# A change to a kernel

A Trainium2 kernel in Tile. Each change is traced through the code before it is run; then its result is given, and at the end why.

## The inputs

From the reference program:

~~~python
D_MODEL = 1024
BATCH = 1
SEQ = 1024
DEPTH = 1
DEC_BATCH = 1
DEC_SEQ = 32
PAST_LEN = 1024
CHUNK = 64
Q_BLOCK = 128
N_HEADS_A = D_MODEL // 256
HEAD_DIM_A = 64
V_DIM_A = 2 * HEAD_DIM_A
QK_WIDTH = N_HEADS_A * 2 * HEAD_DIM_A
WIDTH_A = N_HEADS_A * V_DIM_A
WIDTH_B = D_MODEL - WIDTH_A
A_COLS = 2 * QK_WIDTH + WIDTH_A
IN_COLS = A_COLS + 2 * WIDTH_B
CONV_WIDTH = 31
CONV_PAD = CONV_WIDTH - 1
D_FF = 4 * D_MODEL
N_BUCKETS = 32
MAX_DISTANCE = 128
EPS = 1e-6
NEG_INF = -1e30
kernel_name = 'hymba_diffattn_conformer_stream_step'
_drawn_inputs = setup_inputs
def setup_inputs(seed: int = 0) -> dict:
    key = jax.random.key(seed)
    ks = jax.random.split(key, 24)
    n = jax.random.normal
    f = jnp.float32
    H = N_HEADS_A
    return {
        'x_prompt': n(ks[0], (BATCH, SEQ, D_MODEL), f),
        'x_sample': n(ks[1], (DEC_BATCH, DEC_SEQ, D_MODEL), f),
        'cache_k': n(ks[2], (DEPTH, DEC_BATCH, PAST_LEN, H, 2 * HEAD_DIM_A), f),
        'cache_v': n(ks[3], (DEPTH, DEC_BATCH, PAST_LEN, H, V_DIM_A), f),
        'state_conv': 0.5 * n(ks[4], (DEPTH, DEC_BATCH, CONV_PAD, WIDTH_B), f),
        'rel_bias': 0.5 * n(ks[5], (N_BUCKETS, H), f),
        'ln1_g': 1.0 + 0.05 * n(ks[6], (DEPTH, D_MODEL), f),
        'w_in': n(ks[7], (DEPTH, D_MODEL, IN_COLS), f) * D_MODEL ** -0.5,
        'lambda_q1': 0.1 * n(ks[8], (DEPTH, HEAD_DIM_A), f),
        'lambda_k1': 0.1 * n(ks[9], (DEPTH, HEAD_DIM_A), f),
        'lambda_q2': 0.1 * n(ks[10], (DEPTH, HEAD_DIM_A), f),
        'lambda_k2': 0.1 * n(ks[11], (DEPTH, HEAD_DIM_A), f),
        'subln_g': 1.0 + 0.05 * n(ks[12], (DEPTH, V_DIM_A), f),
        'w_dw': n(ks[13], (DEPTH, CONV_WIDTH, WIDTH_B), f) * CONV_WIDTH ** -0.5,
        'b_dw': 0.02 * n(ks[14], (DEPTH, WIDTH_B), f),
        'conv_ln_g': 1.0 + 0.05 * n(ks[15], (DEPTH, WIDTH_B), f),
        'conv_ln_b': 0.02 * n(ks[16], (DEPTH, WIDTH_B), f),
        'w_out': n(ks[17], (DEPTH, WIDTH_A + WIDTH_B, D_MODEL), f) * (WIDTH_A + WIDTH_B) ** -0.5,
        'ln2_g': 1.0 + 0.05 * n(ks[18], (DEPTH, D_MODEL), f),
        'w_up': n(ks[19], (DEPTH, D_MODEL, D_FF), f) * D_MODEL ** -0.5,
        'w_down': n(ks[20], (DEPTH, D_FF, D_MODEL), f) * D_FF ** -0.5,
        'ln_f_g': 1.0 + 0.05 * n(ks[21], (D_MODEL,), f),
    }
def setup_inputs(seed=0):
    import zlib
    import numpy as np
    out = dict(_drawn_inputs(seed))
    spreads = {}
    factors = {'lambda_k1': 8.0, 'lambda_q2': 8.0, 'b_dw': 4.026, 'conv_ln_b': 7.218}
    for name, (base, spread) in spreads.items():
        noise = np.random.default_rng([zlib.crc32(name.encode()), seed]).standard_normal(out[name].shape)
        drawn = base * np.exp(spread * noise) if base else spread * noise
        out[name] = __import__('jax').numpy.asarray(drawn.astype(out[name].dtype))
    for name, factor in factors.items():
        out[name] = (out[name] * factor).astype(out[name].dtype)
    return out
~~~

## The kernel

This version passes the check below. Parts that the changes do not touch are left out, as marked.

~~~python
from collections import deque
from contextlib import ExitStack
import concourse.bass as bass
import concourse.tile as tile
from concourse import mybir
from concourse._compat import with_exitstack
F32 = mybir.dt.float32
F32R = mybir.dt.float32r
AF = mybir.ActivationFunctionType
ALU = mybir.AluOpType
AX = mybir.AxisListType
P = 128
D = 1024
KC = D // P
NT = 1024
NS = 32
TOK = NT + NS
H = 4
HD = 64
VD = 128
WB = 512
DFF = 4096
CW = 31
PAD = CW - 1
EPS = 1e-6
BIG = 1e30
LAM_INIT = 0.2
GRP = ((0, 384), (384, 384), (768, 288))
TT = [(P * j, P, j // 3, P * (j % 3)) for j in range(8)] + [(NT, NS, 2, 256)]
ORDER, ATT_RATE, CONV_OFF, TAIL_RATE = "a0b1cd23", 4, 3000, 4
OUT_OFF, LN_RATE, LN_AT, TL = 1000, 7, 18, True
C_ID, C_SC, C_M, C_CUT, C_J, C_OH, C_SS, C_END = 0, 128, 192, 194, 0, 128, 512, 640
@with_exitstack
def hybrid_step(ctx: ExitStack, tc: tile.TileContext, t):
    nc = tc.nc
    PS = bass.MemoryType.PSUM
    cp = ctx.enter_context(tc.tile_pool(name="cp", bufs=1))
    act = ctx.enter_context(tc.tile_pool(name="act", bufs=1))
    bigp = ctx.enter_context(tc.tile_pool(name="bigp", bufs=8))
    psS = ctx.enter_context(tc.tile_pool(name="psS", bufs=2, space=PS))
    psM = ctx.enter_context(tc.tile_pool(name="psM", bufs=2, space=PS))
    psT = ctx.enter_context(tc.tile_pool(name="psT", bufs=2, space=PS))
    dram = ctx.enter_context(tc.tile_pool(name="dram", bufs=1, space=bass.MemoryType.DRAM))
    dma = nc.sync.dma_start
    x_p, x_s = t["x_prompt"][0], t["x_sample"][0]
    w_in, w_out = t["w_in"][0], t["w_out"][0]
    w_up, w_down = t["w_up"][0], t["w_down"][0]
    def split(pool, raw, kc, n, eng=None):
        hi = pool.tile([P, kc, n], F32R, tag="whi", name="whi")
        nc.scalar.activation(hi[:], raw, AF.Copy)
        lo = pool.tile([P, kc, n], F32R, tag="wlo", name="wlo")
        (eng or nc.vector).tensor_tensor(lo[:], raw, hi[:].bitcast(F32), ALU.subtract)
        return hi, lo
    def load_block(w, c0, ks=range(KC), eng=None, early=False):
        r = {}
        rp, rt = (tTp, "tT") if early else (rawp, "raw")
        for q in range(0, len(ks), 4):
            kk = ks[q : q + 4]
            n = len(kk)
            raw = rp.tile([P, 4, P], F32, tag=rt, name="raw")
            dma(raw[:, :n], w[P * kk[0] : P * kk[0] + P * n, c0 : c0 + P].rearrange("(c p) n -> p c n", p=P))
            hi, lo = split(wp, raw[:, :n], n, P, eng)
            for c, k in enumerate(kk):
                r[k] = (hi[:, c, :], lo[:, c, :])
        return r
    def load_piece(src):
        kc, n = src.shape[1], src.shape[2]
        raw = wp2.tile([P, kc, n], F32, tag="raw", name="raw", bufs=3)
        dma(raw[:], src)
        return split(wp2, raw[:], kc, n)
    def load_cols(w, c0, n=256, order=(0, 1)):
        r = {}
        for q in order:
            hi, lo = load_piece(w[512 * q : 512 * q + 512, c0 : c0 + n].rearrange("(c p) n -> p c n", p=P))
            for c in range(4):
                r[4 * q + c] = (hi[:, c, :], lo[:, c, :])
        return r
    def products(out, w, ks, cols, xh, xl, k_outer=False):
        seq = [(a, b, k) for a, b in ((0, xh), (0, xl), (1, xh)) for k in ks]
        if k_outer:
            seq.sort(key=lambda e: ks.index(e[2]))
        for i, (a, b, k) in enumerate(seq):
            nc.tensor.matmul(out, w[k][a][:, cols], b[k], start=i == 0, stop=i == len(seq) - 1)
    def out_psum():
        a = psS.tile([P, 2, 512], F32, tag="S", name="pa")
        b = psM.tile([P, 512], F32, tag="mm", name="pb")
        views = [a[:, 0, 0:384], a[:, 1, 0:384], b[:, 0:288]]
        return a[:, :, 0:384], b[:, 0:288], views
    bg = deque()
    def later(fn, off):
        p = tc.cur_priority
        tc.cur_priority = p + off
        fn()
        tc.cur_priority = p
    def tick(n):
        for _ in range(n):
            if bg:
                bg.popleft()()
    cst = cp.tile([P, C_CUT], F32, tag="cst", name="cst")
    mhalf = cp.tile([P, 4], F32, tag="mhalf", name="mhalf")
    ones = cp.tile([P, 1], F32, tag="ones", name="ones")
    nc.gpsimd.memset(mhalf[:], -0.5)
    nc.gpsimd.memset(ones[:], 1.0)
    ident = cst[:, C_ID : C_ID + P]
    def act_tiles(nm):
        hi = [act.tile([P, KC, w], F32R, tag=f"ah{g}", name=f"{nm}h{g}") for g, (_, w) in enumerate(GRP)]
        lo = [act.tile([P, KC, w], F32R, tag=f"al{g}", name=f"{nm}l{g}") for g, (_, w) in enumerate(GRP)]
        return hi, lo
    x2 = [None] * KC
    ph1 = ExitStack()
    accp = ph1.enter_context(tc.tile_pool(name="accp", bufs=4))
    up_ = ph1.enter_context(tc.tile_pool(name="up", bufs=2))
    d0p = ph1.enter_context(tc.tile_pool(name="d0p", bufs=1))
    stp = ph1.enter_context(tc.tile_pool(name="stp", bufs=2))
    ldp = ph1.enter_context(tc.tile_pool(name="ldp", bufs=2))
    tTp = ph1.enter_context(tc.tile_pool(name="tTp", bufs=2))
    rawp = ph1.enter_context(tc.tile_pool(name="rawp", bufs=2))
    wp = ph1.enter_context(tc.tile_pool(name="wp", bufs=4))
    w2 = ph1.enter_context(tc.tile_pool(name="w2", bufs=4))
    w4 = ph1.enter_context(tc.tile_pool(name="w4", bufs=5))
    vp = ph1.enter_context(tc.tile_pool(name="vp", bufs=2))
    sm = ph1.enter_context(tc.tile_pool(name="sm", bufs=4))
    def small_params():
        cs2 = tTp.tile([P, C_END], F32, tag="tT", name="cs2")
        dma(cs2[:], t["cst2"])
        rows = tTp.tile([P, 640], F32, tag="tT", name="rows")
        dma(rows[0:4, 0:P], t["b_dw"].rearrange("o (r p) -> (o r) p", p=P))
# ... lines 128 to 130 left out
        dma(rows[20:21, 0:P], t["subln_g"])
        dma(rows[0:CW, P : P + WB], t["w_dw"][0])
        st = ldp.tile([P, WB], F32, tag="ld", name="st")
        dma(st[0:PAD, :], t["state_conv"][0, 0])
        ps = psT.tile([P, 512], F32, tag="tp", name="pprm")
        nc.tensor.transpose(ps[:, 0:21], rows[0:21, 0:P], ident[0:21, 0:21])
        for c in range(4):
            nc.tensor.transpose(ps[:, 32 + 32 * c : 63 + 32 * c], rows[0:CW, P + P * c : 2 * P + P * c], ident[0:CW, 0:CW])
            nc.tensor.transpose(ps[:, 160 + 32 * c : 190 + 32 * c], st[0:PAD, P * c : P * c + P], ident[0:PAD, 0:PAD])
        pcol = cp.tile([P, 21], F32, tag="pcol", name="pcol")
        nc.vector.tensor_copy(pcol[:], ps[:, 0:21])
        nc.vector.tensor_scalar(pcol[:, 4:12], ps[:, 4:12], 0.5, None, ALU.mult)
        nc.vector.tensor_scalar(pcol[:, 20:21], ps[:, 20:21], 1.0 - LAM_INIT, None, ALU.mult)
        wdw = cp.tile([P, 4, 48], F32, tag="wdw", name="wdw")
        wt = ps[:, 32:160].rearrange("p (c k) -> p c k", c=4)
        nc.vector.tensor_scalar(wdw[:, :, 16:32], wt[:, :, 0:31:2], 0.5, None, ALU.mult)
        nc.vector.tensor_scalar(wdw[:, :, 32:47], wt[:, :, 1:31:2], 0.5, None, ALU.mult)
        nc.vector.tensor_tensor(wdw[:, :, 0:15], wdw[:, :, 16:31], wdw[:, :, 32:47], ALU.add)
        nc.vector.tensor_copy(wdw[:, :, 15:16], wdw[:, :, 31:32])
        st2 = cp.tile([P, 4, 32], F32, tag="st2", name="st2")
        nc.vector.tensor_scalar(
            st2[:, :, 0:PAD], ps[:, 160:288].rearrange("p (c k) -> p c k", c=4)[:, :, 0:PAD], 2.0, None, ALU.mult
        )
        lq = w2.tile([P, 4, HD], F32, tag="w2", name="lq")
        for i, nm in enumerate(("lambda_q1", "lambda_k1", "lambda_q2", "lambda_k2")):
            dma(lq[:, i, :], t[nm].broadcast_to([P, HD]))
        ld = sm.tile([P, 4], F32, tag="ld", name="ld", bufs=1)
# ... lines 158 to 162 left out
        neglam = cp.tile([P, 2], F32, tag="neglam", name="neglam")
        nc.vector.tensor_scalar(ld[:, 0:1], ld[:, 2:3], LAM_INIT, None, ALU.add)
        nc.vector.tensor_tensor(neglam[:, 0:1], ld[:, 3:4], ld[:, 0:1], ALU.subtract)
        nc.vector.scalar_tensor_tensor(
            neglam[:, 1:2], cst[:, C_M + 1 : C_M + 2], neglam[:, 0:1], cst[:, C_M : C_M + 1], ALU.mult, ALU.add
        )
        rb = sm.tile([32, H], F32, tag="rb", name="rb", bufs=1)
        dma(rb[:], t["rel_bias"])
        pb = psT.tile([P, 512], F32, tag="tp", name="pbv")
        nc.tensor.matmul(pb[0:H, 0:384], rb[:], cs2[0:32, C_OH : C_OH + 384], start=True, stop=True)
        bv = w2.tile([H, 384], F32, tag="w2", name="bv")
        nc.vector.tensor_copy(bv[:], pb[0:H, 0:384])
        bvd = dram.tile([H, 384], F32, tag="bvd", name="bvd")
        dma(bvd[:], bv[:])
        hk = w4.tile([P, H, 256], F32, tag="w4", name="hk")
        hs = w2.tile([64, 2, 160], F32, tag="w2", name="hs")
# ... lines 179 to 184 left out
        nbd = dram.tile([H, P, 256], F32, tag="nbd", name="nbd")
        for h2 in range(2):
            pn = psT.tile([P, 512], F32, tag="tp", name="pn")
            nc.tensor.matmul(
                pn[:], cs2[:, C_J : C_J + P], hk[:, 2 * h2 : 2 * h2 + 2, :].rearrange("p h k -> p (h k)"),
                start=True, stop=True,
            )
            nb = w2.tile([P, 2, 256], F32, tag="w2", name="nb")
# ... lines 193 to 195 left out
        pn = psT.tile([P, 512], F32, tag="tp", name="pn2")
        nc.tensor.matmul(
            pn[:, 0:320], cs2[0:64, C_SS : C_SS + P], hs[:].rearrange("p h k -> p (h k)"), start=True, stop=True
        )
        sb = w2.tile([P, 2, 160], F32, tag="w2", name="sb")
        nc.vector.tensor_copy(sb[:].rearrange("p h k -> p (h k)"), pn[:, 0:320])
        sbd = dram.tile([P, 2, 160], F32, tag="sbd", name="sbd")
        dma(sbd[:], sb[:])
        return pcol, wdw, st2, neglam, nbd, sbd
    hTh, hTl = act_tiles("hT")
    hx = [([hTh[g][:, k, :] for k in range(KC)], [hTl[g][:, k, :] for k in range(KC)]) for g in range(3)]
    xts = {}
    def x_load(j):
        c0, n, g, gc = TT[j]
        xts[j] = w4.tile([P, D], F32, tag="w4", name="xt")
        dma(xts[j][:n], x_p[c0 : c0 + n] if n == P else x_s)
    def x_tile(j):
        c0, n, g, gc = TT[j]
        xt = xts[j]
        xn = accp.tile([P, D], F32, tag="acc", name="xn")
        ss = sm.tile([P, 1], F32, tag="ss", name="ss")
        nc.scalar.activation(xn[:n], xt[:n], AF.Square, accum_out=ss[:n])
        rs = sm.tile([P, 1], F32, tag="rs", name="rs")
        nc.vector.tensor_scalar(rs[:n], ss[:n], 1.0 / D, EPS, ALU.mult, ALU.add)
        nc.gpsimd.tensor_tensor(rs[:n], rs[:n], mhalf[:n, 0:1], ALU.pow)
        nc.vector.scalar_tensor_tensor(xn[:n], xt[:n], rs[:n], g1b[:n], ALU.mult, ALU.mult)
        ps = psS.tile([P, 8, P], F32, tag="S", name="pst")
        for k in range(KC):
            nc.tensor.transpose(ps[:, k, :n], xn[:n, P * k : P * k + P], ident[:n, :n])
        nc.scalar.activation(hTh[g][:, :, gc : gc + n], ps[:, :, :n], AF.Copy)
        nc.vector.tensor_tensor(
            hTl[g][:, :, gc : gc + n], ps[:, :, :n], hTh[g][:, :, gc : gc + n].bitcast(F32), ALU.subtract
        )
    acc = [None] * 4
    u2s = [None] * 4
    tT = {}
    kq = {}
    Vh, kns, qbs = {}, {}, {}
    vn = {}
    nbs = {}
    def dense(w, kind, ix, g):
        c0, n = GRP[g]
        pt = psM.tile([P, 512], F32, tag="mm", name="pm")
        ps = pt[:, 0:n]
        products(ps, w, range(KC), slice(0, P), *hx[g])
        if kind == "b":
            if g == 0:
                u2s[ix] = up_.tile([P, 1116], F32, tag="u2", name="u2")
            u2 = u2s[ix]
            m = min(n, NT - c0)
            nc.scalar.activation(u2[:, PAD + c0 : PAD + c0 + m], ps[:, 0:m], AF.Tanh, scale=0.5)
            if m < n:
                nc.scalar.activation(u2[:, 1084:1116], ps[:, m:n], AF.Tanh, scale=0.5)
        elif kind == "a":
            u2 = u2s[ix]
            m = min(n, NT - c0)
            us = u2[:, PAD + c0 : PAD + c0 + m]
            nc.vector.scalar_tensor_tensor(us, us, 1.0, ps[:, 0:m], ALU.add, ALU.mult)
            if m < n:
                us = u2[:, 1084:1116]
                nc.vector.scalar_tensor_tensor(us, us, 1.0, ps[:, m:n], ALU.add, ALU.mult)
        elif kind == "q":
            if g == 0:
                kq["q", ix] = kq_tiles()
                qbs[ix] = vp.tile([P, 2, NS], F32, tag="qb", name="qb", bufs=3)
                nc.gpsimd.memset(qbs[ix][:], 0.0)
            hi, lo = kq["q", ix]
            m = min(n, NT - c0)
            nc.scalar.activation(hi[:, c0 : c0 + m], ps[:, 0:m], AF.Copy, scale=-0.125)
            nc.vector.scalar_tensor_tensor(
                lo[:, c0 : c0 + m], ps[:, 0:m], -0.125, hi[:, c0 : c0 + m].bitcast(F32), ALU.mult, ALU.subtract
            )
            if m < n:
                for h2 in range(2):
                    r = slice(HD * h2, HD * h2 + HD)
                    nc.scalar.activation(qbs[ix][r, h2, :], ps[r, m:n], AF.Copy, scale=-0.125)
        else:
            if g == 0:
                tT[kind, ix] = tTp.tile([P, TOK], F32, tag="tT", name="tT")
            nc.scalar.activation(tT[kind, ix][:, c0 : c0 + n], ps, AF.Copy)
    def natural(src, ps, half):
        for s in range(4):
            c0 = 512 * half + P * s
            nc.tensor.transpose(ps[:, P * s : P * s + P], src[:, c0 : c0 + P], ident)
    def kq_tiles():
        return [bigp.tile([P, TOK], F32R, tag="big", name=nm) for nm in ("kqh", "kql")]
    def kq_split(src):
        hi, lo = kq_tiles()
        nc.scalar.activation(hi[:, 0:NT], src[:, 0:NT], AF.Copy)
        nc.vector.tensor_tensor(lo[:, 0:NT], src[:, 0:NT], hi[:, 0:NT].bitcast(F32), ALU.subtract)
        return hi, lo
    def dense_end(kind, ix):
        if kind == "a":
            u2 = u2s[ix]
            nc.gpsimd.memset(u2[:, 0:PAD], 0.0)
            nc.vector.tensor_copy(u2[:, 1054:1084], st2[:, ix, 0:PAD])
            ps = psM.tile([P, 512], F32, tag="mm", name="pco")
            nc.tensor.transpose(ps[0:PAD, 0:P], u2[:, 1024:1054], ident)
            nc.tensor.transpose(ps[0:PAD, P : 2 * P], u2[:, 1086:1116], ident)
            co = stp.tile([32, 256], F32, tag="st", name="co")
            nc.scalar.activation(co[0:PAD, :], ps[0:PAD, 0 : 2 * P], AF.Copy, scale=0.5)
            dma(t["o_conv_prompt"][0, 0, :, P * ix : P * ix + P], co[0:PAD, 0:P])
            dma(t["o_conv_sample"][0, 0, :, P * ix : P * ix + P], co[0:PAD, P : 2 * P])
            for j in range(49):
                later(lambda: conv_step(ix, j), CONV_OFF)
            if ix == 3:
                for g in range(3):
                    for j in range(3 * g, 3 * g + 3):
                        bg.append(lambda j=j: ln_tile(j))
                    for cb in range(4):
                        bg.append(lambda g=g, cb=cb: ln_back(g, cb))
        elif kind == "k":
            kT = tT.pop(("k", ix))
            kq["k", ix] = kq_split(kT)
            kns[ix] = vp.tile([P, NS], F32, tag="kns", name="kns", bufs=3)
            nc.vector.tensor_copy(kns[ix][:], kT[:, NT:TOK])
            for half in range(2):
                ps = psM.tile([P, 512], F32, tag="mm", name="pk")
                natural(kT, ps, half)
                st = stp.tile([P, 4, P], F32, tag="st", name="stk")
                nc.scalar.activation(st[:].rearrange("p j d -> p (j d)"), ps[:], AF.Copy)
                dma(
                    t["o_k_prompt"][0, 0, 512 * half : 512 * half + 512, ix, :].rearrange("(j p) d -> p j d", p=P),
                    st[:],
                )
            ps = psM.tile([P, 512], F32, tag="mm", name="pk2")
            nc.tensor.transpose(ps[0:NS, 0:P], kT[:, NT:TOK], ident)
            st = stp.tile([P, P], F32, tag="st", name="stk2")
            nc.scalar.activation(st[0:NS, 0:P], ps[0:NS, 0:P], AF.Copy)
            dma(t["o_k_sample"][0, 0, :, ix, :], st[0:NS, 0:P])
        elif kind == "v":
            vT = tT.pop(("v", ix))
            nbs[ix] = vp.tile([P, 256], F32, tag="nb", name="nb")
            dma(nbs[ix][:], nbd[ix])
            Vh[ix] = vp.tile([P, 8, P], F32, tag="V", name="V")
            for half in range(2):
                ps = psM.tile([P, 512], F32, tag="mm", name="pv")
                natural(vT, ps, half)
                nc.scalar.activation(Vh[ix][:, 4 * half : 4 * half + 4, :], ps[:].rearrange("p (j d) -> p j d", j=4), AF.Copy)
            ps = psM.tile([P, 512], F32, tag="mm", name="pv2")
            nc.tensor.transpose(ps[0:NS, 0:P], vT[:, NT:TOK], ident)
            vn[ix] = vp.tile([NS, P], F32, tag="vn", name="vn")
            nc.scalar.activation(vn[ix][:], ps[0:NS, 0:P], AF.Copy)
            dma(t["o_v_prompt"][0, 0, :, ix, :].rearrange("(j p) d -> p j d", p=P), Vh[ix][:])
            dma(t["o_v_sample"][0, 0, :, ix, :], vn[ix][:])
    NY, NE = 543, 558
    d0s = {}
    def conv_step(cb, j):
        u0, u1 = u2s[cb][:, 0:1116:2], u2s[cb][:, 1:1116:2]
        if j == 0:
            acc[cb] = accp.tile([P, 1088], F32, tag="acc", name="acc")
        y0, y1 = acc[cb][:, 0:1086:2], acc[cb][:, 1:1086:2]
        wt = wdw[:, cb, :]
        if j == 0:
            nc.vector.tensor_scalar(y1, u1[:, 0:NY], wt[:, 0:1], pcol[:, cb : cb + 1], ALU.mult, ALU.add)
        elif j < 16:
            nc.vector.scalar_tensor_tensor(y1, u1[:, j : j + NY], wt[:, j : j + 1], y1, ALU.mult, ALU.add)
        elif j == 16:
            d0s[cb] = d0p.tile([P, NE], F32, tag="d0", name="d0")
            nc.vector.tensor_tensor(d0s[cb][:], u0, u1, ALU.subtract)
        elif j < 33:
            i = j - 17
            nc.vector.scalar_tensor_tensor(
                y0, d0s[cb][:, i : i + NY], wt[:, 16 + i : 17 + i], y1 if i == 0 else y0, ALU.mult, ALU.add
            )
        elif j == 33:
            nc.vector.tensor_tensor(u1[:, 0 : NE - 1], u0[:, 1:NE], u1[:, 0 : NE - 1], ALU.subtract)
        else:
            i = j - 34
            nc.vector.scalar_tensor_tensor(
                y1, u1[:, i : i + NY], wt[:, 32 + i : 33 + i], y1, ALU.mult, ALU.add
            )
    yn = {}
    def ln_tile(j):
        c0, n, g, gc = TT[j]
        a0 = c0 if n == P else 1054
        ps = psM.tile([P, 512], F32, tag="mm", name="pln")
        for cb in (3, 2, 1, 0):
            nc.tensor.transpose(ps[:n, P * cb : P * cb + P], acc[cb][:, a0 : a0 + n], ident)
        if j % 2 == 0:
            yn[j // 2] = up_.tile([P, 2, WB], F32, tag="u2", name="yn")
        y = yn[j // 2][:, j % 2, :]
        nc.scalar.activation(y[:n], ps[:n], AF.Copy)
        st = sm.tile([P, 6], F32, tag="st6", name="st6")
        nc.vector.bn_stats(st[:n], y[:n])
        mv = sm.tile([P, 2], F32, tag="mv", name="mv")
        nc.vector.bn_aggr(mv[:n], st[:n])
        rs = sm.tile([P, 2], F32, tag="rsl", name="rsl")
        nc.vector.tensor_scalar(rs[:n, 0:1], mv[:n, 1:2], EPS, None, ALU.add)
        nc.gpsimd.tensor_tensor(rs[:n, 0:1], rs[:n, 0:1], mhalf[:n, 0:1], ALU.pow)
        nc.vector.scalar_tensor_tensor(rs[:n, 1:2], mv[:n, 0:1], -1.0, rs[:n, 0:1], ALU.mult, ALU.mult)
        nc.scalar.activation(y[:n], y[:n], AF.Identity, scale=rs[:n, 0:1], bias=rs[:n, 1:2])
    def ln_back(g, cb):
        c0, w = GRP[g]
        ps = psM.tile([P, 512], F32, tag="mm", name="plb")
        for j in range(3 * g, 3 * g + 3):
            _, n, _, gc = TT[j]
            nc.tensor.transpose(ps[:, gc : gc + n], yn[j // 2][:n, j % 2, P * cb : P * cb + P], ident[:n, :n])
        th = stp.tile([P, 384], F32, tag="st", name="thc")
        gs, bs = pcol[:, 4 + cb : 5 + cb], pcol[:, 8 + cb : 9 + cb]
        nc.scalar.activation(th[:, :w], ps[:, :w], AF.Tanh, scale=gs, bias=bs)
        z2 = acc[cb][:, c0 : c0 + w]
        nc.scalar.activation(z2, ps[:, :w], AF.Identity, scale=gs, bias=bs)
        nc.vector.scalar_tensor_tensor(z2, th[:, :w], 1.0, z2, ALU.add, ALU.mult)
    def to_cat(kc, g, src, c, n):
        hi, lo = cath[g][:, kc, c : c + n], catl[g][:, kc, c : c + n]
        nc.scalar.activation(hi, src, AF.Copy)
        nc.vector.tensor_tensor(lo, src, hi.bitcast(F32), ALU.subtract)
    spilled = {}
    pend = []
    ascr = dram.tile([P, 2, H, TOK], F32, tag="ascr", name="ascr")
    def att_scores(h, i, s0):
# ... lines 408 to 411 left out
        mn = sm.tile([P, 4], F32, tag="mn", name="mn")
        s1 = sm.tile([P, 2], F32, tag="s1", name="s1")
        if i < 4:
            st = psS.tile([P, 2, 512], F32, tag="S", name="ps")
            sc = [st[:, m, 0:nk] for m in range(2)]
        else:
            sc = [psS.tile([P, 1024], F32, tag="S", name="ps")[:, 0:nk] for m in range(2)]
        (kh, kl), (qh, ql) = kq["k", h], kq["q", h]
        for c0 in range(0, nk, 512):
            c1 = min(nk, c0 + 512)
            for n, (a, b) in enumerate(((qh, kh), (qh, kl), (ql, kh))):
                for m in range(2):
                    r = slice(HD * m, HD * m + HD)
                    nc.tensor.matmul(
                        sc[m][:, c0:c1], a[r, P * i : P * i + P], b[r, c0:c1], start=n == 0, stop=n == 2
# ... lines 427 to 430 left out
        for m in range(2):
            if far and i >= 4:
                nc.vector.tensor_reduce(mn[:, m : m + 1], sc[m][:, 0:far], AX.X, ALU.min)
            nc.vector.tensor_tensor_reduce(
                sc[m][:, far:nk], sc[m][:, far:nk], nbv, 1.0, mn[:, m : m + 1] if far else 3e38, ALU.add, ALU.min,
                mn[:, 2 + m : 3 + m],
            )
            if i >= 4 or m == 0:
                pt = w4.tile([P, 1024], F32, tag="w4", name="p")
            p = pt if i >= 4 else pt[:, 512 * m : 512 * m + 512]
            nc.scalar.activation(
                p[:, 0:nk], sc[m], AF.Exp, bias=mn[:, 2 + m : 3 + m], scale=-1.0,
                accum_out=s0 if m == 0 else s1[:, 0:1],
            )
            pm.append(p)
# ... lines 446 to 449 left out
    def att_values(h, i, a, o, ss):
        nb_ = i + 1
        aT = w4.tile([P, 1024], F32, tag="w4", name="aT") if i >= 4 else w2.tile([P, 512], F32, tag="w2", name="aT")
        for j0 in range(0, nb_, 4):
            j1 = min(nb_, j0 + 4)
            ps = psT.tile([P, 512], F32, tag="tp", name="pat")
            for j in range(j0, j1):
                nc.tensor.transpose(ps[:, P * (j - j0) : P * (j - j0) + P], a[:, P * j : P * j + P], ident)
            nc.scalar.activation(aT[:, P * j0 : P * j1], ps[:, 0 : P * (j1 - j0)], AF.Copy)
        po = psT.tile([P, P], F32, tag="tp", name="po")
# ... lines 460 to 463 left out
    def sub_norm(h, g, o, ss, n, nb_, s0, gc):
        rs = sm.tile([P, 3], F32, tag="rsq" if s0 is not None else "rss", name="rsq", bufs=2)
        if s0 is None:
            nc.vector.tensor_scalar(rs[:n, :nb_], ss[:n, :nb_], 1.0 / VD, EPS, ALU.mult, ALU.add)
        else:
            nc.vector.scalar_tensor_tensor(rs[:, :nb_], s0[:, :nb_], EPS, s0[:, :nb_], ALU.mult, ALU.mult)
            nc.vector.scalar_tensor_tensor(rs[:, :nb_], ss[:, :nb_], 1.0 / VD, rs[:, :nb_], ALU.mult, ALU.add)
        nc.gpsimd.tensor_tensor(rs[:n, :nb_], rs[:n, :nb_], mhalf[:n, :nb_], ALU.pow)
        nc.vector.tensor_tensor(
            o[:n, :nb_, :], o[:n, :nb_, :], rs[:n, :nb_].unsqueeze(2).to_broadcast([n, nb_, P]), ALU.mult
        )
        return lambda: sub_norm_out(h, g, o, n, nb_, s0, gc)
    def sub_norm_out(h, g, o, n, nb_, s0, gc):
        ps = psT.tile([P, 512], F32, tag="tp", name="pot")
# ... lines 478 to 483 left out
        for hc, sl, c, m in parts:
            if cath[0] is None:
                hi = w2.tile([P, 384], F32R, tag="w2", name="ahi")[:, 0:m]
                lo = w2.tile([P, 384], F32R, tag="w2", name="alo")[:, 0:m]
# ... lines 488 to 518 left out
    def sample_scores(pr, half, hh):
        ck = t["cache_k"][0, 0]
        if half == 0 and hh == 0:
            ssc[pr] = w4.tile([P, TOK], F32, tag="w4", name="psm")
        if True:
            h = 2 * pr + hh
            kn = ldp.tile([P, 4, P], F32, tag="ld", name="kn")
            dma(kn[:], ck[512 * half : 512 * half + 512, h, :].rearrange("(j p) d -> p j d", p=P))
            pk = psT.tile([P, 512], F32, tag="tp", name="pkc")
            for s in range(4):
                nc.tensor.transpose(pk[:, P * s : P * s + P], kn[:, s, :], ident)
            kc = w2.tile([P, 512], F32, tag="w2", name="kc")
            nc.scalar.activation(kc[:], pk[:], AF.Copy)
            r = slice(64 * hh, 64 * hh + 64)
            ps = psT.tile([P, 512], F32, tag="tp", name="pss")
            nc.tensor.matmul(ps[r, :], qbs[h][:].rearrange("p m q -> p (m q)"), kc[:], start=True, stop=True)
            nc.scalar.activation(ssc[pr][r, 512 * half : 512 * half + 512], ps[r, :], AF.Copy)
    sat = {}
    def sample_softmax(pr):
        p = ssc.pop(pr)
        pn = psT.tile([P, 512], F32, tag="tp", name="psn")
# ... lines 540 to 543 left out
        sb = ldp.tile([P, 160], F32, tag="ld", name="sb")
        dma(sb[:], sbd[:, pr, :])
        mn = sm.tile([P, 1], F32, tag="mns", name="mns", bufs=1)
# ... lines 547 to 549 left out
        s = sm.tile([P, 4], F32, tag="ssm", name="ssm", bufs=1)
        nc.scalar.activation(p[:], p[:], AF.Exp, bias=mn[:, 0:1], scale=-1.0, accum_out=s[:, 0:1])
        nc.vector.reciprocal(s[:, 3:4], s[:, 0:1])
        misc = w2.tile([P, 384], F32, tag="w2", name="misc")
# ... lines 554 to 556 left out
    def sample_combine(pr):
        p, misc, cf = sat[pr]
        pt = psT.tile([P, 512], F32, tag="tp", name="pst2")
        for j in range(8):
            nc.tensor.matmul(pt[:, 64 * j : 64 * j + 64], p[:, P * j : P * j + P], cf, start=True, stop=True)
        aT = w2.tile([P, 512], F32, tag="w2", name="aTs")
        nc.scalar.activation(aT[:], pt[:], AF.Copy)
        sat[pr] = aT, misc
        pt2 = psT.tile([P, 512], F32, tag="tp", name="pst3")
        nc.tensor.matmul(pt2[0:NS, 0:64], p[:, 1024:TOK], cf, start=True, stop=True)
        nc.scalar.activation(misc[0:NS, 64:128], pt2[0:NS, 0:64], AF.Copy)
    sss = {}
    def sample_values(pr, hh):
# ... lines 570 to 573 left out
        if hh == 0:
            sss[pr] = sm.tile([P, 3], F32, tag="sss", name="sss", bufs=1)
        ss = sss[pr]
        if True:
            h = 2 * pr + hh
            po = psT.tile([P, P], F32, tag="tp", name="pso")
            for half in range(2):
                vc = ldp.tile([P, 4, P], F32, tag="ld", name="vc")
                dma(vc[:], cv[512 * half : 512 * half + 512, h, :].rearrange("(j p) d -> p j d", p=P))
                for s_ in range(4):
                    j = 4 * half + s_
                    nc.tensor.matmul(
                        po[0:NS, :], aT[:, 64 * j + 32 * hh : 64 * j + 32 * hh + 32], vc[:, s_, :],
                        start=j == 0, stop=False,
                    )
            nc.tensor.matmul(
                po[0:NS, :], aTn[:, 32 * hh : 32 * hh + 32], vn[h][:], start=False, stop=True
            )
            nc.scalar.activation(o[0:NS, hh, :], po[0:NS, :], AF.Square, accum_out=ss[0:NS, hh : hh + 1])
            nc.scalar.activation(o[0:NS, hh, :], po[0:NS, :], AF.Copy)
        if hh == 1:
            pend.append(sub_norm(2 * pr, 2, o, ss, NS, 2, None, 256))
    xs4 = [None]
    def resid(ob):
        x2[ob] = bigp.tile([P, TOK], F32, tag="big", name="x2")
        xt = tTp.tile([P, 8, P], F32, tag="tT", name="xr")
        cs = slice(P * ob, P * ob + P)
        dma(xt[:], x_p[:, cs].rearrange("(j p) d -> p j d", p=P))
        if ob % 4 == 0:
            xs4[0] = d0p.tile([NS, WB], F32, tag="d0", name="xr2")
            dma(xs4[0][:], x_s[:, P * ob : P * ob + WB])
        xt2 = xs4[0][:, P * (ob % 4) : P * (ob % 4) + P]
        for g, (c0, w) in enumerate(GRP):
            ps = psM.tile([P, 512], F32, tag="mm", name="pxr")
            for j in range(3 * g, 3 * g + 3):
                _, n, _, gc = TT[j]
                nc.tensor.transpose(ps[:, gc : gc + n], xt[:, j, :] if n == P else xt2, ident[:n, :n])
            nc.scalar.activation(x2[ob][:, c0 : c0 + w], ps[:, :w], AF.Copy)
    att, smp = deque(), deque()
    s0s, os_ = {}, {}
    cur = {}
    def scores(h, i):
        g = i // 3
        if i % 3 == 0:
            s0s[h, g] = sm.tile([P, 3], F32, tag="s0", name="s0")
        cur[h, i] = att_scores(h, i, s0s[h, g][:, i % 3 : i % 3 + 1])
    def unit(h, i):
        if i == 0:
            scores(h, 0)
        if i < 7:
            scores(h, i + 1)
        g = i // 3
        if i % 3 == 0:
            os_[h, g] = (
                w2.tile([P, 3, P], F32, tag="w2", name="o"), sm.tile([P, 3], F32, tag="ssq", name="ssq")
            )
        o, ss = os_[h, g]
        att_values(h, i, cur.pop((h, i)), o[:, i % 3, :], ss[:, i % 3 : i % 3 + 1])
        flush()
        if i in (2, 5, 7):
            pend.append(sub_norm(h, g, o, ss, P, i % 3 + 1, s0s[h, g], 0))
    def flush():
        while pend:
            pend.pop(0)()
    def att_tick(n):
        for _ in range(n):
            if att:
                att.popleft()()
            if smp:
                smp.popleft()()
# ... lines 644 to 646 left out
    blocks = []
    for c in ORDER:
        blocks += kvq(int(c)) if c.isdigit() else glu("abcd".index(c))
    cath, catl = [None] * 3, [None] * 3
    x_load(0)
    dma(cst[:], t["cst"])
    g1b = accp.tile([P, D], F32, tag="acc", name="g1b")
    dma(g1b[:], t["ln1_g"].broadcast_to([P, D]))
    x_load(1)
    x_load(2)
    ws = [load_block(w_in, blocks[0][0], eng=nc.gpsimd)]
    x_tile(0)
    x_tile(1)
    x_tile(2)
    ws.append(load_block(w_in, blocks[1][0], eng=nc.gpsimd, early=True))
    for g in range(3):
        if g < 2:
# ... lines 664 to 670 left out
    for n in range(2):
        dense_end(blocks[n][1], blocks[n][2])
    nw = load_block(w_in, blocks[2][0], eng=nc.gpsimd)
    quota = 0.0
    for n in range(2, len(blocks)):
        _, kind, ix = blocks[n]
        w = nw
        if n + 1 < len(blocks):
            nw = load_block(w_in, blocks[n + 1][0], eng=nc.gpsimd)
        quota = min(quota + ATT_RATE, len(att) + 0.99)
        att_tick(int(quota))
        quota -= int(quota)
        for g in range(3):
            dense(w, kind, ix, g)
        dense_end(kind, ix)
        if kind == "v":
            us = [lambda h=ix, i=i: unit(h, i) for i in range(8)]
            att.extend(us)
            if ix % 2:
                pr = ix // 2
                smp.append(lambda pr=pr: sample_softmax(pr))
                smp.append(lambda pr=pr: sample_combine(pr))
                for hh in range(2):
                    smp.append(lambda pr=pr, hh=hh: sample_values(pr, hh))
        if kind == "q" and ix % 2:
            for half in range(2):
                for hh in range(2):
                    smp.append(lambda pr=ix // 2, half=half, hh=hh: sample_scores(pr, half, hh))
        if n >= LN_AT:
            tick(LN_RATE)
    cath, catl = act_tiles("cat")
    cx = [([cath[g][:, k, :] for k in range(KC)], [catl[g][:, k, :] for k in range(KC)]) for g in range(3)]
    for g, (c0, w) in enumerate(GRP):
        for cb in range(4):
            bg.append(lambda cb=cb, g=g, c0=c0, w=w: to_cat(4 + cb, g, acc[cb][:, c0 : c0 + w], 0, w))
    def out_part(ob, w, ks, k_outer=True):
        for g, (c0, n) in enumerate(GRP):
            pt = psM.tile([P, 512], F32, tag="mm", name="pm")
            products(pt[:, 0:n], w, ks, slice(0, P), *cx[g], k_outer=k_outer)
            xs = x2[ob][:, c0 : c0 + n]
            nc.vector.tensor_tensor(xs, pt[:, 0:n], xs, ALU.add)
    while len(att) > 7:
        att_tick(1)
        tick(TAIL_RATE)
    flush()
    from_scratch()
    PARTS = [0, 1], [4, 5, 6, 7], [2, 3]
    def part(i, ob):
        if i == 0:
            resid(ob)
        out_part(ob, load_block(w_out, P * ob, PARTS[i]), PARTS[i])
    for ob in range(4):
        later(lambda: part(0, ob), OUT_OFF)
    filled = False
    while att or smp:
        att_tick(1)
        tick(TAIL_RATE)
        if not bg and not filled:
            filled = True
            for ob in range(4):
                later(lambda: part(1, ob), OUT_OFF)
    flush()
    assert filled
    for ob in range(4):
        part(2, ob)
    ALL = [4, 5, 6, 7, 0, 1, 2, 3]
    for ob in (4, 5):
        resid(ob)
        out_part(ob, load_block(w_out, P * ob, ALL), ALL, False)
    for ob in (6, 7):
        resid(ob)
    ph1.close()
    ph2 = ExitStack()
    tp2 = ph2.enter_context(tc.tile_pool(name="tp2", bufs=2, reuse_waits="tile"))
    wp2 = ph2.enter_context(tc.tile_pool(name="wp2", bufs=4, reuse_waits="tile"))
    fp = ph2.enter_context(tc.tile_pool(name="fp", bufs=4, reuse_waits="tile"))
    ssacc = tp2.tile([P, TOK], F32, tag="r", name="ssacc")
    lnfb = tp2.tile([P, D], F32, tag="lnfb", name="lnfb", bufs=1)
    dma(lnfb[:], t["ln_f_g"].unsqueeze(0).broadcast_to([P, D]))
    korder = [4, 5, 6, 7, 0, 1, 2, 3]
    def square_sum(ob, g):
        c0, w = GRP[g]
        xs = x2[ob][:, c0 : c0 + w]
        if ob == 0:
            nc.scalar.activation(ssacc[:, c0 : c0 + w], xs, AF.Square)
        else:
            sq = tp2.tile([P, 384], F32, tag="hf", name="sq2")
            nc.scalar.activation(sq[:, :w], xs, AF.Square)
            nc.vector.tensor_tensor(ssacc[:, c0 : c0 + w], ssacc[:, c0 : c0 + w], sq[:, :w], ALU.add)
    def wout_evict(ob, g, ps):
        c0, w = GRP[g]
        xs = x2[ob][:, c0 : c0 + w]
        nc.vector.tensor_tensor(xs, ps, xs, ALU.add)
        square_sum(ob, g)
    h2h, h2l = [None] * 3, [None] * 3
    def norm2(g):
        c0, w = GRP[g]
        ps = psT.tile([P, 512], F32, tag="tp", name="pn2")
        for b in range(3):
            n = min(P, w - P * b)
            nc.tensor.matmul(ps[:n, b : b + 1], ssacc[:, c0 + P * b : c0 + P * b + n], ones[:], start=True, stop=True)
        rs = tp2.tile([P, 4], F32, tag="rs2", name="rs2")
        for sl, n in ((slice(0, 3), P),) if w == 384 else ((slice(0, 2), P), (slice(2, 3), NS)):
            nc.vector.tensor_scalar(rs[:n, sl], ps[:n, sl], 1.0 / D, EPS, ALU.mult, ALU.add)
            nc.gpsimd.tensor_tensor(rs[:n, sl], rs[:n, sl], mhalf[:n, sl], ALU.pow)
        pr = psT.tile([P, 512], F32, tag="tp", name="prs")
        for b in range(3):
            n = min(P, w - P * b)
            nc.tensor.matmul(
                pr[:, P * b : P * b + n], rs[:n, b : b + 1].to_broadcast([n, P]), ident[:n, :n], start=True, stop=True
            )
        h2h[g] = act.tile([P, KC, w], F32R, tag=f"ah{g}", name=f"h2h{g}")
        h2l[g] = act.tile([P, KC, w], F32R, tag=f"al{g}", name=f"h2l{g}")
        for k in range(KC):
            hf = tp2.tile([P, 384], F32, tag="hf", name="hf")
            nc.vector.scalar_tensor_tensor(
                hf[:, :w], x2[k][:, c0 : c0 + w], pcol[:, 12 + k : 13 + k], pr[:, :w], ALU.mult, ALU.mult
            )
            nc.scalar.activation(h2h[g][:, k, :], hf[:, :w], AF.Copy)
            nc.vector.tensor_tensor(h2l[g][:, k, :], hf[:, :w], h2h[g][:, k, :].bitcast(F32), ALU.subtract)
    for g in range(3):
        for ob in range(6):
            square_sum(ob, g)
    wl = load_cols(w_out, 768, order=(1, 0))
    wu = None
    for g in range(3):
        for ob in (6, 7):
            ps = psM.tile([P, 512], F32, tag="mm", name="pw")
            v = ps[:, 0 : GRP[g][1]]
            products(v, wl, korder, slice(P * (ob % 2), P * (ob % 2) + P), *cx[g])
            wout_evict(ob, g, v)
        norm2(g)
    hx2 = [([h2h[g][:, k, :] for k in range(KC)], [h2l[g][:, k, :] for k in range(KC)]) for g in range(3)]
    NFG = DFF // 256
    def load_down(fg):
        r = {}
        for half in range(2):
            hi, lo = load_piece(
                w_down[256 * fg : 256 * fg + 256, 512 * half : 512 * half + 512].rearrange("(c p) n -> p c n", p=P)
            )
            for db in range(4):
                r[4 * half + db] = {
                    c: (hi[:, c, P * db : P * db + P], lo[:, c, P * db : P * db + P]) for c in range(2)
                }
        return r
    def up(fg, w):
        fh, fl = [], []
        if fg == 0:
            pre = [out_psum() for cc in range(2)]
            for g in range(3):
                for cc in range(2):
                    products(pre[cc][2][g], w, range(KC), slice(P * cc, P * cc + P), *hx2[g])
        for cc in range(2):
            a, b, v = pre[cc] if fg == 0 else out_psum()
            for g in range(3) if fg else ():
                products(v[g], w, range(KC), slice(P * cc, P * cc + P), *hx2[g])
            r = tp2.tile([P, TOK], F32, tag="r", name="r")
            nc.scalar.activation(r[:, 0:768].rearrange("p (b n) -> p b n", b=2), a, AF.Relu)
            nc.scalar.activation(r[:, 768:TOK], b, AF.Relu)
            nc.vector.tensor_tensor(r[:], r[:], r[:], ALU.mult)
            hi = fp.tile([P, TOK], F32R, tag="fh", name="fh")
            lo = fp.tile([P, TOK], F32R, tag="fl", name="fl")
# ... lines 833 to 836 left out
        return [([f[:, c0 : c0 + n] for f in fh], [f[:, c0 : c0 + n] for f in fl]) for c0, n in GRP]
    full = slice(0, P)
    def down(fg, w, fx):
        for db in range(8):
            a, b, v = out_psum()
            for g in range(3):
                products(v[g], w[db], range(2), full, *fx[g])
            xs = x2[db][:, 0:768].rearrange("p (b n) -> p b n", b=2)
            nc.vector.tensor_tensor(xs, a, xs, ALU.add)
            nc.vector.tensor_tensor(x2[db][:, 768:TOK], b, x2[db][:, 768:TOK], ALU.add)
    wu = load_cols(w_up, 0)
    fx = up(0, wu)
    wd = load_down(0)
    for fg in range(1, NFG):
        wu = load_cols(w_up, 256 * fg)
        fxn = up(fg, wu)
        wdn = load_down(fg)
        down(fg - 1, wd, fx)
        fx, wd = fxn, wdn
    def final(j):
        c0, n, g, gc = TT[j]
        ps = psS.tile([P, 8, P], F32, tag="S", name="pf")
        for k in range(KC):
            nc.tensor.transpose(ps[:n, k, :], x2[k][:, c0 : c0 + n], ident)
        pf = ps[:n].rearrange("p k d -> p (k d)")
        y = tp2.tile([P, TOK], F32, tag="r", name="y")
        ss = tp2.tile([P, 1], F32, tag="ssf", name="ssf")
# ... lines 864 to 868 left out
    for g in range(3):
        c0, wd_ = GRP[g]
        for db in range(8):
            ps = psM.tile([P, 512], F32, tag="mm", name="pd")
# ... lines 873 to 878 left out
_INS = ["x_prompt", "x_sample", "cache_k", "cache_v", "state_conv", "rel_bias", "ln1_g", "w_in",
        "lambda_q1", "lambda_k1", "lambda_q2", "lambda_k2", "subln_g", "w_dw", "b_dw", "conv_ln_g",
        "conv_ln_b", "w_out", "ln2_g", "w_up", "w_down", "ln_f_g"]
_OUTS = [
# ... lines 883 to 886 left out
def _bucket(rel):
    n = abs(rel)
    if n < 8:
        b = n
    else:
        b = 8 + sum(n >= s for s in (12, 16, 23, 32, 46, 64, 91))
    return b + (16 if rel > 0 else 0)
# ... lines 894 to 910 left out
def kernel(**inputs):
# ... lines 912 to 918 left out
    for name in _INS:
        a = _np.ascontiguousarray(inputs[name])
        arrays[f"in_{name}"] = a
        t[name] = nc.dram_tensor(f"in_{name}", a.shape, _mybir.dt.from_np(a.dtype), kind="ExternalInput").ap()
    for name, a in _constants().items():
        arrays[f"in_{name}"] = a
        t[name] = nc.dram_tensor(f"in_{name}", a.shape, F32, kind="ExternalInput").ap()
    for name, shape in _OUTS:
        t[name] = nc.dram_tensor(name, shape, F32, kind="ExternalOutput").ap()
# ... lines 928 to 932 left out
~~~

## The check

Each version is built for the chip and then run in the instruction-level simulator with its race detector on. The run must end, and the outputs must be finite and agree with the reference within bounds. A version can fail by a data race, a semaphore race, a deadlock, NaN or inf, wrong values, a read of memory that it has not written, or a refusal by the build. The simulator fills memory that was never written with NaN and refuses most reads of bytes that still belong to an earlier tile. Tile gives a tile its slot at its first write; tiles of one tag take their slots in the order in which the code first writes them, while other ready work may be reordered; a deadlock over slots is found when the kernel is built. The race detector takes semaphore waits and drains, with what follows from them, as order. Queue order serves between TensorE's matmuls and transposes, except in the row-tile case below; on another engine it does not order a compute instruction's write after an earlier compute instruction's read, whatever the distance. It also counts as data races, when nothing orders them, two engines on one PSUM bank and 32-partition quadrant, reads included; two matmuls from different row tiles of one tiling mode into one bank and quadrant; and two Pool instructions in which different Q7 cores both read or both write the same 16 partitions, the cores being counted from each operand's start partition. A wait on an engine's compute instruction covers its earlier compute instructions. Most reads of SBUF or PSUM bytes last written under another tensor's name are refused, padding included.

## Change 1, to the kernel above

~~~diff
--- before.py
+++ after.py
@@ -27,7 +27,7 @@
 LAM_INIT = 0.2
 GRP = ((0, 384), (384, 384), (768, 288))
 TT = [(P * j, P, j // 3, P * (j % 3)) for j in range(8)] + [(NT, NS, 2, 256)]
-ORDER, ATT_RATE, CONV_OFF, TAIL_RATE = "a0b1cd23", 4, 3000, 4
+ORDER, ATT_RATE, CONV_OFF, TAIL_RATE = "a0b1cd23", 3, 3000, 3
 OUT_OFF, LN_RATE, LN_AT, TL = 1000, 7, 18, True
 C_ID, C_SC, C_M, C_CUT, C_J, C_OH, C_SS, C_END = 0, 128, 192, 194, 0, 128, 512, 640
 @with_exitstack
@@ -108,17 +108,17 @@
         return hi, lo
     x2 = [None] * KC
     ph1 = ExitStack()
-    accp = ph1.enter_context(tc.tile_pool(name="accp", bufs=4))
+    accp = ph1.enter_context(tc.tile_pool(name="accp", bufs=1))
     up_ = ph1.enter_context(tc.tile_pool(name="up", bufs=2))
+    w4 = ph1.enter_context(tc.tile_pool(name="w4", bufs=5))
+    w2 = ph1.enter_context(tc.tile_pool(name="w2", bufs=4))
+    vp = ph1.enter_context(tc.tile_pool(name="vp", bufs=2))
+    ldp = ph1.enter_context(tc.tile_pool(name="ldp", bufs=2))
+    stp = ph1.enter_context(tc.tile_pool(name="stp", bufs=2))
     d0p = ph1.enter_context(tc.tile_pool(name="d0p", bufs=1))
-    stp = ph1.enter_context(tc.tile_pool(name="stp", bufs=2))
-    ldp = ph1.enter_context(tc.tile_pool(name="ldp", bufs=2))
     tTp = ph1.enter_context(tc.tile_pool(name="tTp", bufs=2))
     rawp = ph1.enter_context(tc.tile_pool(name="rawp", bufs=2))
     wp = ph1.enter_context(tc.tile_pool(name="wp", bufs=4))
-    w2 = ph1.enter_context(tc.tile_pool(name="w2", bufs=4))
-    w4 = ph1.enter_context(tc.tile_pool(name="w4", bufs=5))
-    vp = ph1.enter_context(tc.tile_pool(name="vp", bufs=2))
     sm = ph1.enter_context(tc.tile_pool(name="sm", bufs=4))
     def small_params():
         cs2 = tTp.tile([P, C_END], F32, tag="tT", name="cs2")
@@ -226,7 +226,6 @@
         nc.vector.tensor_tensor(
             hTl[g][:, :, gc : gc + n], ps[:, :, :n], hTh[g][:, :, gc : gc + n].bitcast(F32), ALU.subtract
         )
-    acc = [None] * 4
     u2s = [None] * 4
     tT = {}
     kq = {}
@@ -342,8 +341,6 @@
     d0s = {}
     def conv_step(cb, j):
         u0, u1 = u2s[cb][:, 0:1116:2], u2s[cb][:, 1:1116:2]
-        if j == 0:
-            acc[cb] = accp.tile([P, 1088], F32, tag="acc", name="acc")
         y0, y1 = acc[cb][:, 0:1086:2], acc[cb][:, 1:1086:2]
         wt = wdw[:, cb, :]
         if j == 0:
@@ -369,12 +366,11 @@
     def ln_tile(j):
         c0, n, g, gc = TT[j]
         a0 = c0 if n == P else 1054
-        ps = psM.tile([P, 512], F32, tag="mm", name="pln")
+        ps = psM.tile([P, 4, P], F32, tag="mm", name="pln")
         for cb in (3, 2, 1, 0):
-            nc.tensor.transpose(ps[:n, P * cb : P * cb + P], acc[cb][:, a0 : a0 + n], ident)
-        if j % 2 == 0:
-            yn[j // 2] = up_.tile([P, 2, WB], F32, tag="u2", name="yn")
-        y = yn[j // 2][:, j % 2, :]
+            nc.tensor.transpose(ps[:n, cb, :], acc[cb][:, a0 : a0 + n], ident)
+        yn[j] = ac[:, :, c0 : c0 + P] if n == P else up_.tile([P, 4, P], F32, tag="u2", name="yn")
+        y = yn[j]
         nc.scalar.activation(y[:n], ps[:n], AF.Copy)
         st = sm.tile([P, 6], F32, tag="st6", name="st6")
         nc.vector.bn_stats(st[:n], y[:n])
@@ -390,7 +386,7 @@
         ps = psM.tile([P, 512], F32, tag="mm", name="plb")
         for j in range(3 * g, 3 * g + 3):
             _, n, _, gc = TT[j]
-            nc.tensor.transpose(ps[:, gc : gc + n], yn[j // 2][:n, j % 2, P * cb : P * cb + P], ident[:n, :n])
+            nc.tensor.transpose(ps[:, gc : gc + n], yn[j][:n, cb, :], ident[:n, :n])
         th = stp.tile([P, 384], F32, tag="st", name="thc")
         gs, bs = pcol[:, 4 + cb : 5 + cb], pcol[:, 8 + cb : 9 + cb]
         nc.scalar.activation(th[:, :w], ps[:, :w], AF.Tanh, scale=gs, bias=bs)
@@ -650,7 +646,9 @@
     cath, catl = [None] * 3, [None] * 3
     x_load(0)
     dma(cst[:], t["cst"])
-    g1b = accp.tile([P, D], F32, tag="acc", name="g1b")
+    ac = accp.tile([P, 4, 1088], F32, tag="acc", name="ac")
+    acc = [ac[:, cb, :] for cb in range(4)]
+    g1b = ac[:, 3, 0:D]
     dma(g1b[:], t["ln1_g"].broadcast_to([P, D]))
     x_load(1)
     x_load(2)
@@ -733,11 +731,7 @@
     assert filled
     for ob in range(4):
         part(2, ob)
-    ALL = [4, 5, 6, 7, 0, 1, 2, 3]
-    for ob in (4, 5):
-        resid(ob)
-        out_part(ob, load_block(w_out, P * ob, ALL), ALL, False)
-    for ob in (6, 7):
+    for ob in range(4, KC):
         resid(ob)
     ph1.close()
     ph2 = ExitStack()
@@ -754,7 +748,7 @@
         if ob == 0:
             nc.scalar.activation(ssacc[:, c0 : c0 + w], xs, AF.Square)
         else:
-            sq = tp2.tile([P, 384], F32, tag="hf", name="sq2")
+            sq = tp2.tile([P, 384], F32, tag="sq", name="sq2")
             nc.scalar.activation(sq[:, :w], xs, AF.Square)
             nc.vector.tensor_tensor(ssacc[:, c0 : c0 + w], ssacc[:, c0 : c0 + w], sq[:, :w], ALU.add)
     def wout_evict(ob, g, ps):
@@ -789,15 +783,15 @@
             nc.scalar.activation(h2h[g][:, k, :], hf[:, :w], AF.Copy)
             nc.vector.tensor_tensor(h2l[g][:, k, :], hf[:, :w], h2h[g][:, k, :].bitcast(F32), ALU.subtract)
     for g in range(3):
-        for ob in range(6):
+        for ob in range(4):
             square_sum(ob, g)
-    wl = load_cols(w_out, 768, order=(1, 0))
+    wl = [load_cols(w_out, 512, order=(1, 0)), load_cols(w_out, 768, order=(1, 0))]
     wu = None
     for g in range(3):
-        for ob in (6, 7):
+        for ob in range(4, KC):
             ps = psM.tile([P, 512], F32, tag="mm", name="pw")
             v = ps[:, 0 : GRP[g][1]]
-            products(v, wl, korder, slice(P * (ob % 2), P * (ob % 2) + P), *cx[g])
+            products(v, wl[(ob - 4) // 2], korder, slice(P * (ob % 2), P * (ob % 2) + P), *cx[g])
             wout_evict(ob, g, v)
         norm2(g)
     hx2 = [([h2h[g][:, k, :] for k in range(KC)], [h2l[g][:, k, :] for k in range(KC)]) for g in range(3)]
~~~

### Trace

1. The diff in order.
- `ATT_RATE` and `TAIL_RATE` drop from 4 to 3: trip counts of `att_tick` and `tick` only.
- `accp` goes from `bufs=4` to `bufs=1`; `w4`, `w2`, `vp`, `ldp`, `stp` move earlier in the pool order with unchanged depths.
- `acc = [None] * 4` and the per-`cb` allocation in `conv_step` go away.
- `ln_tile` uses a `[P, 4, P]` PSUM tile of tag "mm", and `yn[j]` becomes a view of `ac` for full tiles, or an `up_` tile of tag "u2" for j=8. `ln_back` reads `yn[j][:n, cb, :]`.
- In the main body `ac = accp.tile([P, 4, 1088], ..., tag="acc")`; `acc[cb]` are views of it, and `g1b = ac[:, 3, 0:D]`.
- The phase-1 w_out work for ob 4 and 5 goes; only `resid(ob)` runs for 4 to 7. Phase 2 loads a two-element `wl` and runs ob 4 to 7.
- `sq2` moves to its own tag "sq".

2. Rates. Can `assert filled` fail? The string gives 8 glu blocks and, going by the name `kvq`, three blocks per head (the helper's lines are left out), 20 in all. With v ending each head, 8 units of the last head remain after the loop. `bg` starts with 9 `ln_tile` plus 12 `ln_back` = 21 entries; ticks at n=18 and 19 take 14, leaving 7, and 12 `to_cat` make 19. The `len(att) > 7` loop takes one trip, leaving 16. The tail loop then runs at least 7 trips of 3: 13, 10, 7, 4, 1, 0. `filled` is set on the sixth trip. On that reading the assert holds.

3. Space. Old `accp`: 4 slots × 1088 × 4 = 17408 bytes. New: 1 × 4 × 1088 × 4 = 17408 bytes. Phase 1 is unchanged in size. Phase 2 gains 2 × 384 × 4 = 3072 bytes for "sq". Summing printed tags, phase 2 is about 98 KB: tp2 near 18.7 KB, wp2 12288 + 32768, fp 33792. Phase 1, about 107 KB, lives in the same region, so the growth is small against it.

4. Who else uses tag "acc" of `accp`? Three places asked for it before: `g1b`, `conv_step` and `x_tile`. The diff removes the request in `conv_step` and replaces `g1b`. `x_tile` has no changed line above its `hTl` statement, so it still reads `xn = accp.tile([P, D], F32, tag="acc", name="xn")`. With `bufs=1` the tag has one slot for `ac` and every `xn`.

5. Slots by hand. First write to `ac`: `dma(g1b[:], t["ln1_g"].broadcast_to([P, D]))`, in the code before `x_tile(0)`. Tiles of one tag are first written in code order, so `ac` takes the only slot, slot 0. Next comes `x_tile(0)`: its first write to `xn` is `nc.scalar.activation(xn[:n], xt[:n], AF.Square, accum_out=ss[:n])`. That instruction needs a slot of tag "acc". None is free, so it waits for the release of `ac`.

6. When is `ac` released? A release depends on all accessors of the tile. Its accessors include, in `x_tile(0)` itself, `nc.vector.scalar_tensor_tensor(xn[:n], xt[:n], rs[:n], g1b[:n], ALU.mult, ALU.mult)`, since `g1b` is now a view of `ac`. This instruction also writes `xn` and reads `rs`, which comes from `ss` written by the Square activation. So: Square waits for the slot; the slot waits for the multiply; the multiply waits for Square. That is a closed cycle within the first trip.

7. Could another accessor order rescue it? Question: might `xn` get the slot before `ac`? Then `xn` would have to be finished before `ac` is written, but the multiply that reads `g1b` needs `xn` in place, so the cycle would close the other way round too. Besides, the stated rule puts `ac` first. Further accessors only lengthen the life of `ac`: `conv_step` writes `acc[cb]`, `ln_tile` reads it, `to_cat` reads it near the end of phase 1, and every conv input `u2` derives from `hTh`, filled by `x_tile`. In the old code slot counts gave `g1b` one slot and the `xn` tiles the other three, so no cycle existed there.

8. Could `xn` be a sub-view or have a tag of its own? The printed line names the pool and the tag explicitly, and the default-tag rule does not apply. The middle and last trips (x_tile 1 to 8) hit the same obstacle; the left-out lines 664 to 670 hold later calls and cannot free the slot for trip 0.

9. Remaining places, briefly. `ln_tile(j)` transposes columns c0..c0+127 of all four `acc` rows into PSUM and then overwrites those same columns from it; the write depends on that PSUM, so it follows the reads. For j=8, a0 = 1054 and columns 1054 to 1085 are read before `ln_back(2, cb)` writes columns 768 to 1055, and the shared tile carries that dependency. `ln_back` for cb writes only row cb, whose three views it has just transposed; other rows remain intact. The PSUM tile [P, 4, P] is 2048 bytes, one bank.

10. `bn_stats` now takes a [n, 4, 128] operand instead of [n, 512] with a 6-wide output; the Trainium skill does not say how that instruction treats the middle dimension. This lies downstream of the cycle in any schedule.

11. Phase 2. `wl` makes four pieces, filling all four "whi" and "wlo" slots of `wp2`; raw has three and rotates after each split. `load_cols(w_up, 0)` waits for pieces whose readers are the ob 4 to 7 products, all earlier in the code, so this wait can be met. `(ob - 4) // 2` selects 0, 0, 1, 1 and `ob % 2` the halves of columns 512 and 768: right. `square_sum` starts for ob 0 to 3, and `wout_evict` adds 4 to 7.

12. Weighing. The accumulator layout, rates, and phase 2 trace through, with `bn_stats` left uncertain. The slot cycle of tag "acc" is met at `x_tile(0)`, does not depend on schedule, and precedes all run-time values. The forecast is that the build finds a deadlock over slots.

Verdict before the run: it deadlocks (chance of passing: 3 in 100).

### Result

The version deadlocked.

~~~text
DeadlockException: Deadlock detected!
Tile qb_3619 (needed by I-3620, InstMemset from kernel.py::260) is waiting for a slot of tag 'qb' (without tag= or offset=, a tile's tag is its name) of pool 'vp' (bufs=3); all of that tag's slots are held by qb_1720, qb_3006, qb_799.
Tile xn_144 (needed by I-146, InstActivation from kernel.py::217) is waiting for a slot of tag 'acc' of pool 'accp' (bufs=1); all of that tag's slots are held by ac_126.
Tile xt_250 (needed by I-251, InstDMACopy from kernel.py::211) is waiting for a slot of tag 'w4' of pool 'w4' (bufs=5); all of that tag's slots are held by xt_123, xt_128, xt_130, xt_210, xt_230.
Tile raw_642 (needed by I-643, InstDMACopy from kernel.py::61) is waiting for a slot of tag 'raw' (without tag= or offset=, a tile's tag is its name) of pool 'rawp' (bufs=2); all of that tag's slots are held by raw_630, raw_636.
Tile whi_632 (needed by I-633, InstActivation from kernel.py::50) is waiting for a slot of tag 'whi' (without tag= or offset=, a tile's tag is its name) of pool 'wp' (bufs=4); all of that tag's slots are held by whi_134, whi_140, whi_200, whi_206.
Tile kn_2047 (needed by I-2048, InstDMACopy from kernel.py::522) is waiting for a slot of tag 'ld' of pool 'ldp' (bufs=2); all of that tag's slots are held by kn_1959, kn_1999.
If the tiles on a line above must be live at the same time, raise bufs= for their tag or give some of them another tag.
  line 922, in kernel: with _tile.TileContext(nc, schedule_with_timeline_sim=TL) as tc:
~~~

## Trying a fix

Steps 5 and 6 found this fault: xn_144 waits at line 217 for the slot of `acc` held by ac_126. A repair must give `xn` bytes without a second slot: rows 0 to 2 of `ac`, idle until the convolution and clear of `g1b` in row 3.

~~~diff
--- before.py
+++ after.py
@@ -213,5 +213,5 @@
         c0, n, g, gc = TT[j]
         xt = xts[j]
-        xn = accp.tile([P, D], F32, tag="acc", name="xn")
+        xn = ac[:, j % 3, 0:D]
         ss = sm.tile([P, 1], F32, tag="ss", name="ss")
         nc.scalar.activation(xn[:n], xt[:n], AF.Square, accum_out=ss[:n])
~~~

The only slot now has one claimant, so the cycle is gone, and the other waits printed should go with it. Three rows rotate as three slots did, and Tile orders each reuse by its accesses. Every `x_tile` comes before `conv_step` in the code, since `dense` needs all of `hx`. No space is added. The chief risk is `bn_stats` on the [n, 4, 128] view; lesser ones are the left-out lines and phase 2's total. Chance of passing: 81 in 100.

The patched version passed the check.

The run confirms that the build, outputs and race check accept the patched version, including `bn_stats` on the [n, 4, 128] view; it was not run on a chip. The patch cures the fault for the check and keeps the whole change. No other printed line requests "acc". One correction to the forecast: "`dense` needs all of `hx`" is false of one call, which reads `*hx[g]`; the three calls before `dense_end` need all. That every `x_tile` precedes `conv_step` also rests on lines 664 to 670, which are left out and hold its later calls. A tag of its own for `xn`, or a higher `bufs`, would also break the cycle, but would take more space; whether that space is there was not counted.

## Why change 1 failed

The rule that decides the case comes from Tile's release step: a slot frees only when every accessor of its tile is done. An instruction that reads a view such as `g1b` is an accessor of `ac`, so the release of the slot waits for it.

Before the change `g1b` was a tile of its own in a pool with `bufs=4`, which left three slots for `xn`, so no `xn` had to wait for `g1b` to be released.

On a chip. The build stops while the instructions are being ordered, so no program exists and nothing reaches a chip.

The trace in hindsight. Steps 4 to 6 decided it, and they hold.

Two steps hold a false statement, and neither touches the verdict. Step 1 says that `ldp` and `stp` move earlier in the pool order. They now stand before `d0p`, but `ldp` goes from fifth place to sixth and `stp` from fourth to seventh. Step 9 says of `ln_back` "whose three views it has just transposed". For g=2 only j=6 and j=7 are views of `ac`; j=8 is an `up_` tile, so there are two views.

Recounted and right: 21 entries, 14 ticked, 19 after `to_cat`, sixth tail trip; 17408 bytes on both sides; 3072 bytes for "sq".

Step 2 leaned on the left-out `kvq`, which it said. Step 10's doubt about `bn_stats` on a [n, 4, 128] view is settled for the simulator only: the patched version keeps that view and passed.

To carry over. When a change merges several tiles of a tag into one long-lived tile and cuts `bufs` to 1, search for every remaining request of that tag, and check whether any remaining access to the tile that holds the slot, through a view or not, depends directly or through other instructions on the tile that waits for it.
